# A change to a kernel

A Trainium2 kernel in raw Bass. Each change is traced through the code before it is run; then its result is given, and at the end why.

## The inputs

From the reference program:

~~~python
D_MODEL = 1024
BATCH = 1
SEQ = 1024
DEPTH = 2
N_A_LAYERS = DEPTH // 2
N_B_LAYERS = DEPTH - N_A_LAYERS
HG_HEADS = 8
HG_DK = 128
HG_DV = D_MODEL // HG_HEADS
HG_KEY_WIDTH = HG_HEADS * HG_DK
HG_VAL_WIDTH = HG_HEADS * HG_DV
HG_CHUNK = 64
SWA_Q_HEADS = 16
SWA_KV_HEADS = 4
SWA_GROUP = SWA_Q_HEADS // SWA_KV_HEADS
SWA_HEAD_DIM = 64
SWA_WIDTH = SWA_Q_HEADS * SWA_HEAD_DIM
SWA_KV_WIDTH = SWA_KV_HEADS * SWA_HEAD_DIM
WINDOW = 128
SWA_BLOCK = WINDOW
MEM_TOKENS = 256
MEM_HEADS = 4
MEM_HEAD_DIM = 128
MEM_WIDTH = MEM_HEADS * MEM_HEAD_DIM
ROPE_THETA = 10000.0
NORM_EPS = 1e-6
A_IN_SPLITS = (HG_KEY_WIDTH, HG_KEY_WIDTH, HG_VAL_WIDTH, HG_VAL_WIDTH, MEM_WIDTH, MEM_WIDTH)
B_IN_SPLITS = (SWA_WIDTH, SWA_WIDTH, MEM_WIDTH, MEM_WIDTH)
A_IN_WIDTH = sum(A_IN_SPLITS)
B_IN_WIDTH = sum(B_IN_SPLITS)
A_OUT_WIDTH = HG_VAL_WIDTH + MEM_WIDTH
B_OUT_WIDTH = SWA_WIDTH + MEM_WIDTH
kernel_name = "yoco_hgrn2_swa_sink_memory_trunk"
_drawn_inputs = setup_inputs
def setup_inputs(seed: int = 0) -> dict:
    key = jax.random.key(seed)
    ks = jax.random.split(key, 20)
    def nrm(k, shape, scale):
        return jax.random.normal(k, shape, jnp.float32) * scale
    x = nrm(ks[0], (BATCH, SEQ, D_MODEL), 1.0)
    mem = nrm(ks[1], (BATCH, MEM_TOKENS, D_MODEL), 1.0)
    offsets = jax.random.randint(ks[2], (BATCH, 1), 0, 4096, dtype=jnp.int32)
    positions = offsets + jnp.arange(SEQ, dtype=jnp.int32)[None, :]
    return {
        "x": x,
        "mem": mem,
        "positions": positions,
        "pre_norm_g": 1.0 + nrm(ks[3], (DEPTH, D_MODEL), 0.02),
        "post_norm_g": 1.0 + nrm(ks[4], (DEPTH, D_MODEL), 0.02),
        "mem_norm_g": 1.0 + nrm(ks[5], (DEPTH, D_MODEL), 0.02),
        "w_mem_kv": nrm(ks[6], (DEPTH, D_MODEL, 2 * MEM_WIDTH), D_MODEL ** -0.5),
        "a_w_in": nrm(ks[7], (N_A_LAYERS, D_MODEL, A_IN_WIDTH), D_MODEL ** -0.5),
        "a_lb_logits": nrm(ks[8], (N_A_LAYERS + 1, HG_KEY_WIDTH), 0.5),
        "a_out_norm_g": 1.0 + nrm(ks[9], (N_A_LAYERS, HG_VAL_WIDTH), 0.02),
        "a_w_out": nrm(ks[10], (N_A_LAYERS, A_OUT_WIDTH, D_MODEL), A_OUT_WIDTH ** -0.5),
        "kv_norm_g": 1.0 + nrm(ks[11], (D_MODEL,), 0.02),
        "w_kv_shared": nrm(ks[12], (D_MODEL, 2 * SWA_KV_WIDTH), D_MODEL ** -0.5),
        "b_w_in": nrm(ks[13], (N_B_LAYERS, D_MODEL, B_IN_WIDTH), D_MODEL ** -0.5),
        "b_sinks": nrm(ks[14], (N_B_LAYERS, SWA_Q_HEADS), 0.5),
        "b_w_out": nrm(ks[15], (N_B_LAYERS, B_OUT_WIDTH, D_MODEL), B_OUT_WIDTH ** -0.5),
    }
def setup_inputs(seed=0):
    import zlib
    import numpy as np
    out = dict(_drawn_inputs(seed))
    spreads = {}
    factors = {'mem_norm_g': 7.435, 'a_out_norm_g': 10.677, 'kv_norm_g': 17.197, 'b_sinks': 48.527}
    for name, (base, spread) in spreads.items():
        noise = np.random.default_rng([zlib.crc32(name.encode()), seed]).standard_normal(out[name].shape)
        drawn = base * np.exp(spread * noise) if base else spread * noise
        out[name] = __import__('jax').numpy.asarray(drawn.astype(out[name].dtype))
    for name, factor in factors.items():
        out[name] = (out[name] * factor).astype(out[name].dtype)
    return out
~~~

## The kernel

This version passes the check below. Parts that the changes do not touch are left out, as marked.

~~~python
from contextlib import ExitStack
import numpy as np
import concourse.bass as bass
from concourse import mybir
F32 = mybir.dt.float32
F32R = mybir.dt.float32r
I32 = mybir.dt.int32
U8 = mybir.dt.uint8
ACT = mybir.ActivationFunctionType
ALU = mybir.AluOpType
AX = mybir.AxisListType
P = 128
D = 1024
T = 1024
KB = D // P
HALF = 512
HEADS = 8
CH = T // P
LEVELS = 7
MT = 256
MH = 4
EB = 12
GROUPS = 4
DH = 64
# ... lines 25 to 31 left out
N_AM = N_H + 4 * HEADS
N_AO = N_AM + 4 * MH
N_K = N_AO + KB
# ... lines 35 to 40 stand in the diff
        self.n = base + 4 * stage + i
        self.before = base // 2 + 2 * stage + i // 2
# ... lines 43 to 45 left out
def build(nc, x, mem, positions, pre_g, post_g, mem_g, w_mem, a_w_in, lb_logits, out_g, a_w_out, kv_g,
          w_kv, b_w_in, sinks, b_w_out, c_ident, c_level, c_window, c_freq, h_dram, k_dram, out):
    ctx = ExitStack()
    with ctx:
# ... lines 50 to 60 left out
        X = sb("X", [P, 16, T], F32R)
# ... lines 62 to 73 left out
        out_col = sb("out_col", [P, HEADS])
        lb2 = sb("lb2", [P, 2, HEADS])
        lb = sb("lb", [P, HEADS])
        oml = sb("oml", [P, HEADS])
        lbt = sb("lbt", [P, 2, HEADS])
        freq = sb("freq", [P, 1])
        sink_b = sb("sink_b", [P, 4 * GROUPS])
        eps_c = sb("eps_c", [P, 1])
        ST = sb("ST", [P, 2, P])
        EL = sb("EL", [P, CH])
# ... lines 84 to 99 left out
        PT = ar("PT", 9, [P, T])
# ... lines 101 to 104 left out
        RB0 = PT
# ... lines 106 to 122 left out
        OLO = ar("OLO", 0, [P, 8, T], F32R)
# ... lines 124 to 128 left out
        VALL = ar("VALL", 4, [P, CH, 2 * P])
        VG = ar("VG", 6, [P, CH, DH])
# ... lines 131 to 144 left out
        SC = psum("SC", [P, 2, HALF])
        OB = psum("OB", [P, HALF])
        MB = psum("MB", [P, HALF])
        SCF = SC[:, :, :].rearrange("p a t -> p (a t)")
# ... lines 149 to 163 left out
        s_rb0 = sem("s_rb0")
# ... lines 165 to 194 left out
        s_rnl = sem("s_rnl")
# ... lines 196 to 251 left out
        s_vg = sem("s_vg")
# ... lines 253 to 273 left out
        def _(sp):
            for dst, src in (
# ... lines 276 to 278 left out
                (sink_b[:, :], sinks[0:1, :].to_broadcast([P, 4 * GROUPS])),
# ... lines 280 to 283 left out
            def load(t, src, rows=KB):
                wait(sp, s_wlo, t.n - 1)
                sp.dma_start(w_raw[:, t.slot, 0:rows, :], src).then_inc(s_w_in[t.slot], 16)
            def part(w, at):
                return w[bass.ds(at, 1)].rearrange("a p k c -> (a p) k c")
            def load_head(h):
                for i, which in enumerate((0, 3, 1, 2)):
                    load(Tile(N_H, h, i), part(a_w_in, which * KB + h))
            load_head(0)
            with sp.Fori(1, HEADS) as h:
                load_head(h)
            def load_mem(base, layer, m):
                w, at = (a_w_in, 4 * KB) if layer == 0 else (b_w_in, 2 * KB)
                load(Tile(base, m, 0), part(w, at + MH + m))
                load(Tile(base, m, 1), part(w, at + m))
                load(Tile(base, m, 2), part(w_mem, layer * 2 * MH + m))
                load(Tile(base, m, 3), part(w_mem, layer * 2 * MH + MH + m))
# ... lines 301 to 306 left out
            with sp.Fori(0, MH) as m:
# ... lines 308 to 311 left out
            with sp.Fori(0, GROUPS) as g:
# ... lines 313 to 315 left out
            with sp.Fori(0, MH) as m:
# ... lines 317 to 319 left out
        def _(pe):
            def x_hi(e, half):
                return X[:, e, half * HALF:(half + 1) * HALF]
            def x_lo(e, half):
                return X[:, 8 + e, half * HALF:(half + 1) * HALF]
# ... lines 325 to 333 stand in the diff
                    wh, wl = w_hi[:, t.slot, e, :], w_lo[:, t.slot, e, :]
                    for a, (w, act) in enumerate(((wh, hi), (wh, lo), (wl, hi))):
                        for half in range(2):
                            mm = nc.tensor.matmul(Z[:, t.slot, half * HALF:(half + 1) * HALF], w, act(e, half),
# ... lines 338 to 347 stand in the diff
                    for a, (w, act) in enumerate(((w_hi, MHI), (w_hi, MLO), (w_lo, MHI))):
# ... lines 349 to 351 left out
                for u in between:
# ... lines 353 to 361 left out
            def hgrn_units(r):
                def v_turn(part):
                    def unit():
# ... lines 365 to 372 left out
                    return unit
                def diagonal(part):
# ... lines 375 to 380 stand in the diff
                                                  q_of(r)[:, at:at + P], start=True, stop=True)
                        mm.then_inc(s_diag, 1)
                    return unit
                def level(l):
                    def unit():
                        pe.wait_ge(s_hat, LEVELS * r + l + 1)
                        if l < 2:
                            pe.wait_ge(s_diag_ev, 2 * r + l + 1)
                        else:
                            pe.wait_ge(s_pred, LEVELS * r + l - 1)
                        for c in range(CH):
                            mm = nc.tensor.matmul(SC[:, l % 2, c * 64:(c + 1) * 64], KH[:, l % 2, c * P:(c + 1) * P],
                                                  QH[:, l % 2, c * 64:(c + 1) * 64], start=True, stop=True)
                        mm.then_inc(s_lev, 1)
                    return unit
                def kd_turn(part):
                    def unit():
# ... lines 398 to 406 left out
                    return unit
                def chunk(c):
                    def unit():
# ... lines 410 to 419 left out
                        if c > 0:
                            pe.wait_ge(s_st, (CH - 1) * r + c)
# ... lines 422 to 425 left out
                        if c < CH - 1:
                            nc.tensor.matmul(MB[:, 0:P], KDT[:, c * P:(c + 1) * P], VN[:, c * P:(c + 1) * P],
                                             start=True, stop=True).then_inc(s_stm, 1)
                    return unit
                def norm(part):
                    def unit():
                        pe.wait_ge(s_osq, 2 * r + part + 1)
                        nc.tensor.matmul(SC[:, part, :], ones[:, :], SQ[:, :], start=True, stop=True).then_inc(s_oss, 1)
# ... lines 434 to 443 stand in the diff
            def head_stage(h, units):
                tq, tg, tf, tv = (Tile(N_H, h, i) for i in range(4))
                first = isinstance(h, int) and h == 0
                if not first:
                    pe.wait_ge(s_sg, 10 * h - 3)
                tile(tq, units[0], ready=(lambda e: pe.wait_ge(s_xlo, e + 1)) if first else None)
                if not first:
                    pe.wait_ge(s_tv, h)
                tile(tg, units[1])
                pe.wait_ge(s_silu, 2 * h + 1)
# ... lines 454 to 465 stand in the diff
                    nc.tensor.matmul(MB[:, 0:MT], ones[:, :], MSQ[:, e % 2, :], start=(e == 0), stop=(e == KB - 1))\
                      .then_inc(s_mss, 1)
            def mem_units(layer, m):
                r = MH * layer + m
                def v_turn():
# ... lines 471 to 474 left out
                def scores(j):
                    def unit():
                        if j == 0:
                            pe.wait_ge(s_km, r + 1)
                            pe.wait_ge(s_mq, r + 1)
                        if j >= 2:
                            pe.wait_ge(s_mexp, 4 * r + j - 1)
                        for a in range(2):
                            at = (2 * j + a) * P
                            mm = nc.tensor.matmul(SC[:, j % 2, a * MT:(a + 1) * MT], MQ[:, at:at + P], KM[:, :],
                                                  start=True, stop=True)
                        mm.then_inc(s_msc, 1)
                    return unit
                def turn(j):
                    def unit():
                        pe.wait_ge(s_mpn, 4 * r + j + 1)
                        if j == 0:
                            pe.wait_ge(s_vm, r + 1)
                        else:
                            pe.wait_ge(s_mpt, 4 * r + j)
                        for b in range(2):
                            for a in range(2):
                                mm = nc.tensor.transpose(MB[:, (2 * b + a) * P:(2 * b + a + 1) * P],
                                                         MP[:, j % 2, a, b * P:(b + 1) * P], ident[:, :])
                        mm.then_inc(s_mpT, 1)
                    return unit
                def values(half):
                    def unit():
                        pe.wait_ge(s_mpt, 4 * r + 2 * half + 2)
                        if half == 1:
                            pe.wait_ge(s_mo, 2 * r + 1)
                        for b in range(2):
                            mm = nc.tensor.matmul(OB[:, :], VM[:, b, :], PTM[:, b, half * HALF:(half + 1) * HALF],
                                                  start=(b == 0), stop=(b == 1))
# ... lines 509 to 515 stand in the diff
                first = isinstance(m, int) and m == 0
                if not first:
                    pe.wait_ge(s_km, r)
                tile(tg, units[0])
                if not first:
                    pe.wait_ge(s_tvm, r)
                tile(tq, units[1])
# ... lines 523 to 525 left out
                mem_tile(tk)
                pe.wait_ge(s_mq, r + 1)
# ... lines 528 to 539 stand in the diff
                    if not (isinstance(s, int) and s == 0 and i < 2):
                        pe.wait_ge(s_y, KB * layer + 4 * s + i - 1)
                    tile(t, rows=EB, lo=o_lo, ready=ready)
                def split(e):
                    pe.wait_ge(s_olo, EB * layer + e + 1)
                r = MH * (layer + 1)
# ... lines 546 to 570 left out
            tile(Tile(N_K, 0, 0), ready=lambda e: pe.wait_ge(s_xlo, KB + e + 1))
# ... lines 572 to 586 left out
            def swa_units(r):
                def scores(b):
                    def unit():
# ... lines 590 to 596 stand in the diff
                            lo = P if b == 0 else 0
                            sc = SC[:, p, :].rearrange("q (h k) -> q h k", h=2)
                            mm = nc.tensor.matmul(sc[:, :, lo:2 * P], QR[:, p, b * P:(b + 1) * P],
                                                  KP[:, :, (b - 1) * P + lo:(b + 1) * P], start=True, stop=True)
                            mm.then_inc(s_sc, 1)
                    return unit
                def turn(b, k):
                    def unit():
                        pe.wait_ge(s_spn, CH * r + b + 1)
                        if b:
                            pe.wait_ge(s_spt, 15 * r + 2 * b - 1 + k)
                        for h in range(4):
                            mm = nc.tensor.transpose(MB[:, h * P:(h + 1) * P],
                                                     SM[:, b % 2, (2 * h + k) * P:(2 * h + k + 1) * P], ident[:, :])
                        mm.then_inc(s_spT, 1)
                    return unit
# ... lines 613 to 619 stand in the diff
                            for k in blocks:
                                heads = PTS[:, k, odd:4:2, :]
                                mm = nc.tensor.matmul(OB[odd * DH:(odd + 1) * DH, 0:2 * P],
# ... lines 623 to 637 stand in the diff
                tile(tiles[0], units[0])
                pe.wait_ge(s_rot, 2 + 2 * g) if not (isinstance(g, int) and g == 0) else pe.wait_ge(s_tvs, 2)
                tile(tiles[1], units[1])
# ... lines 641 to 653 stand in the diff
        def _(act):
            A = nc.scalar.activation
            def w_high(t, scaled=None, rows=slice(0, KB), extra=False):
# ... lines 657 to 660 left out
                A(w_hi[:, t.slot, rows, :], w_raw[:, t.slot, rows, :], ACT.Copy).then_inc(s_whi_x if extra else s_whi, 1)
            def sigmoid(z, tmp, steps, at, clamped, clamp_at):
                A(tmp, z, ACT.Exp, scale=-1.0).then_inc(steps, 1)
                act.wait_ge(clamped, clamp_at)
                A(tmp, tmp, ACT.Ln, bias=1.0).then_inc(steps, 1)
                act.wait_ge(steps, at + 2)
                A(tmp, tmp, ACT.Exp, scale=-1.0).then_inc(steps, 1)
# ... lines 668 to 674 left out
            A(lbt[:, :, :], lb2[:, :, :], ACT.Exp).then_inc(s_lb, 1)
# ... lines 676 to 683 stand in the diff
                A(X[:, e, :], XS[:, e % 2, :], ACT.Copy).then_inc(s_xhi, 1)
            def hgrn_steps(r):
# ... lines 686 to 691 left out
                def level(l):
                    half = 1 << l
                    e = E2[:, l % 2, :].rearrange("p (n f i) -> p n f i", f=2, i=half)
                    act.wait_ge(s_dif, 8 * r + l + 1)
                    A(e[:, :, 0, :], e[:, :, 0, :], ACT.Exp, scale=-1.0)
                    A(e[:, :, 1, :], e[:, :, 1, :], ACT.Exp).then_inc(s_dec, 1)
                def q_decay():
                    act.wait_ge(s_hat, LEVELS * r + 6)
                    A(E2[:, 1, :], CUM[:, :], ACT.Exp).then_inc(s_dec, 1)
                    A(EL[:, :], CUM[:, P - 1:T:P], ACT.Exp).then_inc(s_el, 1)
# ... lines 702 to 712 left out
                def inverse(part):
                    act.wait_ge(s_oss, 2 * r + part + 1)
# ... lines 715 to 736 stand in the diff
                    sigmoid(Z[:, 0, :], T1, s_sg, 10 * h, s_clamp, 3 * h + 1)
                if attend:
# ... lines 739 to 752 stand in the diff
                    square(0)
                if project:
# ... lines 755 to 757 left out
                    A(T1, Z[:, 0, :], ACT.Exp, scale=-1.0).then_inc(s_sg, 1)
                    act.wait_ge(s_clamp, 3 * h + 3)
                    A(T2, T1, ACT.Ln, bias=1.0).then_inc(s_sg, 1)
                    act.wait_ge(s_sg, 10 * h + 8)
                    A(T2, T2, ACT.Exp, scale=-1.0).then_inc(s_sg, 1)
                    act.wait_ge(s_k, h + 1)
                    A(T2, T2, ACT.Ln, scale=oml[:, bass.ds(h, 1)], bias=lb[:, bass.ds(h, 1)]).then_inc(s_sg, 1)
                if attend:
# ... lines 766 to 770 left out
            head_stage(0, True, False)
            with act.Fori(1, HEADS) as h:
                head_stage(h, True, True)
            head_stage(HEADS, False, True)
            def mem_prepare(layer):
# ... lines 776 to 781 left out
                A(RBM[:, :], MB[:, 0:MT], ACT.Ln, scale=1.0 / D, bias=eps_c[:, :]).then_inc(s_rbm, 1)
                act.wait_ge(s_rbm, 2 * layer + 1)
                A(RBM[:, :], RBM[:, :], ACT.Exp, scale=-0.5).then_inc(s_rbm, 1)
# ... lines 785 to 787 left out
            def mem_attend(layer, m):
                r = MH * layer + m
# ... lines 790 to 792 left out
                def exps(j):
                    act.wait_ge(s_mneg, 4 * r + j + 1)
                    for a in range(2):
                        e = A(MP[:, j % 2, a, :], SC[:, j % 2, a * MT:(a + 1) * MT], ACT.Exp, scale=MEM_SCALE,
                              bias=sm_neg[:, j % 2, a:a + 1], accum_out=sm_den[:, j % 2, a:a + 1])
                    e.then_inc(s_mexp, 1)
                def p_copy(j):
                    act.wait_ge(s_mpT, 4 * r + j + 1)
                    A(PTM[:, :, j * 2 * P:(j + 1) * 2 * P], MB[:, :], ACT.Copy).then_inc(s_mpt, 1)
                return v_copy, exps, p_copy
            def mem_stage(base, layer, m, project, attend, gain, last=False):
                r = MH * layer + m
                if attend:
                    v_copy, exps, p_copy = mem_attend(layer, m - 1)
                    act.wait_ge(s_mm, Tile(base, m, 0).n)
                    A(TVM[:, :], Z[:, 1, 0:MT], ACT.Copy).then_inc(s_tvm, 1)
                if project:
                    w_high(Tile(base, m, 1), 20 + 2 * m + 2 if gain else None)
                if attend:
                    v_copy()
                    exps(0)
                    exps(1)
                    p_copy(0)
                    exps(2)
                    p_copy(1)
                    exps(3)
                    p_copy(2)
                if project:
# ... lines 821 to 824 left out
                if attend:
                    p_copy(3)
                if project:
# ... lines 828 to 836 left out
            def mem_phase(base, layer):
                mem_prepare(layer)
                gain = layer == 1
                mem_stage(base, layer, 0, True, False, gain)
                with act.Fori(1, MH - gain) as m:
                    mem_stage(base, layer, m, True, True, gain)
                if gain:
                    mem_stage(base, layer, MH - 1, True, True, gain, last=True)
                mem_stage(base, layer, MH, False, True, gain)
            def out_phase(base, layer):
                w_high(Tile(base, 0, 0), rows=slice(KB, EB), extra=True)
                for e in range(EB):
                    if e == 0:
                        wait(act, s_mm, base)
                        if layer == 0:
                            act.wait_ge(s_on, 2 * HEADS)
                        else:
                            act.wait_ge(s_so, CH * GROUPS)
                    if e == KB:
                        act.wait_ge(s_mo, 2 * MH * (layer + 1))
                    A(X[:, e, :], O[:, e, :], ACT.Copy).then_inc(s_ohi, 1)
                def one(s, i, last=False):
                    t = Tile(base, s, i)
                    j = 4 * s + i
                    if not last:
                        w_high(Tile(base, s, i + 1) if i < 3 else Tile(base, s + 1, 0), rows=slice(0, EB))
# ... lines 863 to 866 left out
                    A(O[:, j, :], Z[:, i % 2, :], ACT.Copy, scale=post_col[:, layer, j:j + 1]).then_inc(s_y, 1)
# ... lines 868 to 873 left out
                A(RB[:, :], SCF, ACT.Ln, scale=1.0 / D, bias=eps_c[:, :])\
                    .then_inc(s_rbl, 1)
                act.wait_ge(s_rbl, layer + 1)
                A(RB[:, :], RB[:, :], ACT.Exp, scale=-0.5).then_inc(s_rb, 1)
# ... lines 878 to 885 left out
            A(RB[:, :], SCF, ACT.Ln, scale=1.0 / D, bias=eps_c[:, :])\
                .then_inc(s_rb2l, 1)
            act.wait_ge(s_rb2l, 1)
            A(RB[:, :], RB[:, :], ACT.Exp, scale=-0.5).then_inc(s_rb2, 1)
# ... lines 890 to 910 left out
            def swa_attend(r):
                def exps(b):
                    lo = P if b == 0 else 0
                    sm = SM[:, b % 2, :].rearrange("p (h k) -> p h k", h=4)
                    act.wait_ge(s_sneg, CH * r + b + 1)
                    for h in range(4):
                        A(sm[:, h, lo:], sm[:, h, lo:], ACT.Exp, scale=SWA_SCALE, bias=sm_neg[:, b % 2, h:h + 1],
                          accum_out=sm_den[:, b % 2, h:h + 1])
                    A(sm_snk[:, b % 2, :], sm_snk[:, b % 2, :], ACT.Exp).then_inc(s_sexp, 1)
                def p_copy(b, k):
                    act.wait_ge(s_spT, 15 * r + (2 * b + k if b else 1))
                    if b:
                        act.wait_ge(s_spv, CH * r + b)
                    A(PTS[:, k, :, :], MB[:, :], ACT.Copy).then_inc(s_spt, 1)
                return exps, p_copy
            def swa_stage(g, project, attend):
# ... lines 927 to 940 stand in the diff
                    sigmoid(Z[:, i, :], T1, s_ssg, 6 * g + 3 * i, s_sclamp, 2 * g + i + 1)
                scaled = 4 + 4 * g
# ... lines 943 to 959 stand in the diff
                        act.wait_ge(s_vs, 4)
                    else:
                        act.wait_ge(s_spv, CH * g)
                    A(VG[:, :, :], VALL[:, :, bass.ds(g * DH, DH)], ACT.Copy).then_inc(s_vg, 1)
            swa_stage(0, True, False)
            with act.Fori(1, GROUPS) as g:
                swa_stage(g, True, True)
            swa_stage(GROUPS, False, True)
# ... lines 968 to 970 left out
        def _(dve):
# ... lines 972 to 974 left out
            def w_low(t, rows=slice(0, KB), extra=False):
                dve.wait_ge(s_whi_x if extra else s_whi, (1 + (t.n > N_AO)) if extra else t.n + 1)
                TT(w_lo[:, t.slot, rows, :], w_raw[:, t.slot, rows, :], w_hi[:, t.slot, rows, :].bitcast(F32),
                   ALU.subtract).then_inc(s_wlo_x if extra else s_wlo, 1)
            nc.vector.memset(ones[:, :], 1.0).then_inc(s_memset, 1)
            nc.vector.memset(eps_c[:, :], EPS).then_inc(s_memset, 1)
# ... lines 981 to 989 left out
            dve.wait_ge(s_lbd, 3)
# ... lines 991 to 997 stand in the diff
                dve.wait_ge(s_xhi, e + 1)
                dve.wait_ge(s_xs, e + 1)
                TT(X[:, 8 + e, :], XS[:, e % 2, :], X[:, e, :].bitcast(F32), ALU.subtract).then_inc(s_xlo, 1)
            def clamp(tmp, steps, at, sem_):
                dve.wait_ge(steps, at)
                TS(tmp, tmp, BIG, None, ALU.min).then_inc(sem_, 1)
            def hgrn_steps(r):
                def dif(l):
                    half = 1 << l
                    e = E2[:, l % 2, :].rearrange("p (n b) -> p n b", b=2 * half)
                    c = CUM[:, :].rearrange("p (n b) -> p n b", b=2 * half)
                    if l == 0:
                        dve.wait_ge(s_cum, r + 1)
                    if l >= 2:
                        dve.wait_ge(s_hat, LEVELS * r + l - 1)
                    TT(e, c, c[:, :, half - 1:half].to_broadcast([P, T // (2 * half), 2 * half]), ALU.subtract)\
                        .then_inc(s_dif, 1)
                def dif_end():
                    dve.wait_ge(s_hat, LEVELS * r + LEVELS)
                    c = CUM[:, :].rearrange("p (n b) -> p n b", b=P)
                    TT(E2[:, 0, :].rearrange("p (n b) -> p n b", b=P), c[:, :, P - 1:P].to_broadcast([P, CH, P]), c,
                       ALU.subtract).then_inc(s_dif, 1)
# ... lines 1020 to 1036 left out
                def state(c):
                    dve.wait_ge(s_stm, (CH - 1) * r + c + 1)
                    st = MB[:, 0:P]
                    if c == 0:
                        i = nc.vector.tensor_copy(ST[:, 1, :], st)
                    else:
                        dve.wait_ge(s_el, r + 1)
                        dve.wait_ge(s_st, (CH - 1) * r + c)
                        i = STT(ST[:, (c + 1) % 2, :], ST[:, c % 2, :], EL[:, c:c + 1], st, ALU.mult, ALU.add)
                    i.then_inc(s_st, 1)
                def gate(part):
                    o = O[:, bass.ds(r, 1), part * HALF:(part + 1) * HALF]
                    dve.wait_ge(s_osq, 2 * r + part + 1)
                    STT(o, OB[:, :].unsqueeze(1), out_col[:, bass.ds(r, 1)], o, ALU.mult, ALU.mult).then_inc(s_og, 1)
                return dif, dif_end, diagonal, merge, state, gate
# ... lines 1052 to 1059 stand in the diff
                    diagonal(0)
                    diagonal(1)
                    dif(2)
                    merge(0)
                    dif(3)
                    merge(1)
                if project:
# ... lines 1067 to 1070 left out
                if attend:
                    dif(4)
                    merge(2)
                    dif(5)
# ... lines 1075 to 1080 stand in the diff
                    dve.wait_ge(s_sg, 10 * h + 6)
# ... lines 1082 to 1106 stand in the diff
                head_stage(h, True, True)
            head_stage(HEADS, False, True)
# ... lines 1109 to 1118 left out
            def mem_attend(layer, m):
                r = MH * layer + m
# ... lines 1121 to 1126 left out
                def normalise(j):
                    dve.wait_ge(s_mexp, 4 * r + j + 1)
                    nc.vector.reciprocal(sm_inv[:, j % 2, 0:2], sm_den[:, j % 2, 0:2]).then_inc(s_minv, 1)
                    dve.wait_ge(s_minv, 4 * r + j + 1)
                    for a in range(2):
                        i = TS(MP[:, j % 2, a, :], MP[:, j % 2, a, :], sm_inv[:, j % 2, a:a + 1], None, ALU.mult)
                    i.then_inc(s_mpn, 1)
                def gate(half):
                    dve.wait_ge(s_mpv, 2 * r + half + 1)
                    o = O[:, bass.ds(m + 8, 1), half * HALF:(half + 1) * HALF]
                    TT(o, OB[:, :].unsqueeze(1), o, ALU.mult).then_inc(s_mo, 1)
                return maximum, normalise, gate
            def mem_stage(base, layer, m, project, attend):
                r = MH * layer + m
                if attend:
                    maximum, normalise, gate = mem_attend(layer, m - 1)
                    maximum(0)
                if project:
                    w_low(Tile(base, m, 1))
                if attend:
                    maximum(1)
                    normalise(0)
                    maximum(2)
                    normalise(1)
                    maximum(3)
                    normalise(2)
                if project:
# ... lines 1154 to 1157 left out
                if attend:
                    normalise(3)
                    gate(0)
                    gate(1)
                if project:
# ... lines 1163 to 1192 left out
            def mem_phase(base, layer):
                mem_prepare(layer)
                mem_stage(base, layer, 0, True, False)
                with dve.Fori(1, MH) as m:
                    mem_stage(base, layer, m, True, True)
                mem_stage(base, layer, MH, False, True)
            def out_phase(base, layer):
                w_low(Tile(base, 0, 0), rows=slice(KB, EB), extra=True)
                for e in range(EB):
                    dve.wait_ge(s_ohi, EB * layer + e + 1)
                    lo = X[:, 12 + e, :] if e < 4 else OLO[:, e - 4, :]
                    TT(lo, O[:, e, :], X[:, e, :].bitcast(F32), ALU.subtract).then_inc(s_olo, 1)
                for j in range(1, KB):
                    w_low(Tile(base, j // 4, j % 4), rows=slice(0, EB))
# ... lines 1207 to 1237 left out
            def swa_attend(r):
                def mask(b):
                    lo = P if b == 0 else 0
# ... lines 1241 to 1243 left out
                    for p in range(2):
                        dve.wait_ge(s_sc, 16 * r + 2 * b + p + 1)
                        TT(sm[:, 2 * p:2 * p + 2, lo:], SC[:, p, :].rearrange("p (h k) -> p h k", h=2)[:, :, lo:],
                           bc(window[:, lo:], 2), ALU.add).then_inc(s_msk, 1)
                    dve.wait_ge(s_msk, 16 * r + 2 * b + 2)
                    nc.vector.tensor_reduce(sm_max[:, b % 2, :], sm[:, :, lo:], AX.X, ALU.max).then_inc(s_smax, 1)
                    dve.wait_ge(s_smax, CH * r + b + 1)
                    sink = sink_b[:, bass.ds(4 * r, 4)]
                    STT(sm_max[:, b % 2, :], sm_max[:, b % 2, :], SWA_SCALE, sink, ALU.mult, ALU.max).then_inc(s_sm, 1)
                    dve.wait_ge(s_sm, 2 * (CH * r + b) + 1)
                    TT(sm_snk[:, b % 2, :], sink, sm_max[:, b % 2, :], ALU.subtract).then_inc(s_sm, 1)
                    TS(sm_neg[:, b % 2, :], sm_max[:, b % 2, :], -1.0, None, ALU.mult).then_inc(s_sneg, 1)
                def normalise(b):
                    lo = P if b == 0 else 0
                    sm = SM[:, b % 2, :].rearrange("p (h k) -> p h k", h=4)
                    dve.wait_ge(s_sexp, CH * r + b + 1)
                    TT(sm_den[:, b % 2, :], sm_den[:, b % 2, :], sm_snk[:, b % 2, :], ALU.add).then_inc(s_sden, 1)
                    dve.wait_ge(s_sden, CH * r + b + 1)
                    nc.vector.reciprocal(sm_inv[:, b % 2, :], sm_den[:, b % 2, :]).then_inc(s_sinv, 1)
                    dve.wait_ge(s_sinv, CH * r + b + 1)
                    for h in range(4):
                        i = TS(sm[:, h, lo:], sm[:, h, lo:], sm_inv[:, b % 2, h:h + 1], None, ALU.mult)
                    i.then_inc(s_spn, 1)
                def gate(b):
                    dve.wait_ge(s_spv, CH * r + b + 1)
                    o = O[:, bass.ds(2 * r, 2), b * P:(b + 1) * P]
                    TT(o, OB[:, 0:2 * P].rearrange("p (a t) -> p a t", a=2), o,
                       ALU.mult).then_inc(s_so, 1)
                return mask, normalise, gate
# ... lines 1273 to 1286 stand in the diff
                    TT(O[:, bass.ds(2 * g + i, 1), :], Z[:, i:i + 1, :], T1.unsqueeze(1), ALU.mult).then_inc(s_sgate, 1)
                if attend:
                    dve.wait_ge(s_mm, Tile(N_S, g, 0).n)
                    rotate(1, 2 + 2 * (g - 1) + 1, QR[:, 1, :], RA)
# ... lines 1291 to 1311 stand in the diff
            swa_stage(GROUPS, False, True)
# ... lines 1313 to 1315 left out
        def _(pool):
# ... lines 1317 to 1346 left out
            with pool.Fori(1, HEADS) as r:
                hgrn(r)
            def load_memory(layer):
                if layer == 0:
                    pool.wait_ge(s_on, 2 * HEADS)
                else:
                    pool.wait_ge(s_so, CH * GROUPS)
# ... lines 1354 to 1375 left out
            def scale(t, col):
# ... lines 1377 to 1379 left out
            scale(Tile(N_K, 0, 0), kv_col[:, :])
            pool.dma_start(RTP[:, :], positions.to_broadcast([P, T])).then_inc(s_pos, 16)
            for i in range(1, 4):
                scale(Tile(N_K, 0, i), kv_col[:, :])
            scale(Tile(N_S, 0, 0), pre_col[:, 1, :])
# ... lines 1385 to 1393 left out
            def swa(g, first=False):
                for i in range(1, 4):
                    scale(Tile(N_S, g, i), pre_col[:, 1, :])
                scale(Tile(N_S, g + 1, 0), pre_col[:, 1, :])
# ... lines 1398 to 1405 left out
            with pool.Fori(1, GROUPS) as g:
                swa(g)
            load_memory(1)
            def mem_scale(m):
                scale(Tile(N_BM, m, 1), pre_col[:, 1, :])
                scale(Tile(N_BM, m + 1, 0), pre_col[:, 1, :])
            mem_scale(0)
            with pool.Fori(1, MH - 1) as m:
                mem_scale(m)
            scale(Tile(N_BM, MH - 1, 1), pre_col[:, 1, :])
# ... lines 1416 to 1423 left out
def constants():
    ident = np.eye(P, dtype=np.float32)
    s = np.arange(P)[:, None]
    level = np.zeros((P, LEVELS, CH, P // 2), np.float32)
    for l in range(LEVELS):
        half = 1 << l
        t = np.arange(P).reshape(-1, 2, half)[:, 1, :].reshape(1, -1)
        level[:, l] = ((s // (2 * half) == t // (2 * half)) & (s // half % 2 == 0))[:, None, :]
# ... lines 1432 to 1436 left out
    return {"c_ident": ident, "c_level": level.reshape(P, LEVELS, HALF), "c_window": window, "c_freq": freq}
# ... lines 1438 to 1446 left out
def _layout(i):
    b = i["b_w_in"][0]
    kv = i["w_kv_shared"]
    return [
# ... lines 1451 to 1455 left out
        ("wkv", _tiles(np.concatenate([_rotary(kv[:, :GROUPS * DH]), kv[:, GROUPS * DH:]], 1))),
# ... lines 1457 to 1459 left out
def kernel(**inputs):
# ... lines 1461 to 1464 left out
    for name, a in _layout({n: np.asarray(a) for n, a in inputs.items()}) + list(constants().items()):
        a = np.ascontiguousarray(a)
        arrays[f"in_{name}"] = a
        args.append(nc.dram_tensor(f"in_{name}", a.shape, mybir.dt.from_np(a.dtype), kind="ExternalInput").ap())
    args.append(nc.dram_tensor("h_scratch", (P, KB, T), F32, kind="Internal").ap())
    args.append(nc.dram_tensor("k_scratch", (GROUPS, 2, DH // 2, T), F32, kind="Internal").ap())
    args.append(nc.dram_tensor("out_0", (P, KB, T), F32, kind="ExternalOutput").ap())
# ... lines 1472 to 1474 left out
~~~

## The check

Each version is built for the chip and then run in the instruction-level simulator with its race detector on. The run must end, and the outputs must be finite and agree with the reference within bounds. A version can fail by a data race, a semaphore race, a deadlock, NaN or inf, wrong values, a read of memory that it has not written, or a refusal by the build. The simulator fills memory that was never written with NaN and refuses most reads of bytes that still belong to an earlier tile.

## Change 1, to the kernel above

~~~diff
--- before.py
+++ after.py
@@ -35,6 +35,7 @@
 N_S = N_K + 4
 N_BM = N_S + 4 * GROUPS
 N_BO = N_BM + 4 * MH
+SWA_ROUNDS = (4, 7, 10, 13, 16, 19, 22, 25, 28, 30)
 class Tile:
     def __init__(self, base, stage, i):
         self.slot = i % 2
@@ -325,9 +326,8 @@
             def o_lo(e, half):
                 row = X[:, 12 + e, :] if e < 4 else OLO[:, e - 4, :]
                 return row[:, half * HALF:(half + 1) * HALF]
-            def tile(t, between=(), rows=KB, hi=x_hi, lo=x_lo, ready=None):
+            def tile(t, between=None, rows=KB, hi=x_hi, lo=x_lo, ready=None):
                 wait(pe, s_wlo, t.n + 1)
-                units, done = list(between), 0
                 for e in range(rows):
                     if ready:
                         ready(e)
@@ -338,10 +338,8 @@
                                                   start=(e == 0 and a == 0), stop=(e == rows - 1 and a == 2))
                     if e == rows - 1:
                         mm.then_inc(s_mm, 1)
-                    until = len(units) * (e + 1) // rows
-                    for u in units[done:until]:
+                    for u in (between or {}).get(e, ()):
                         u()
-                    done = until
             def mem_tile(t, between=()):
                 wait(pe, s_wlo, t.n + 1)
                 for e in range(KB):
@@ -375,6 +373,8 @@
                     def unit():
                         pe.wait_ge(s_k, r + 1)
                         pe.wait_ge(s_silu, 2 * r + 1)
+                        if part == 1:
+                            pe.wait_ge(s_rnl, 2 * r + 1)
                         for c in range(4):
                             at = (4 * part + c) * P
                             mm = nc.tensor.matmul(SC[:, part, c * P:(c + 1) * P], KK[:, at:at + P],
@@ -434,10 +434,10 @@
                     return unit
                 v, d, l, kd, c, n = v_turn, diagonal, level, kd_turn, chunk, norm
                 return (
-                    [v(0), d(0), v(1), d(1), l(0), l(1)],
-                    [l(2), l(3), l(4), l(5)],
-                    [l(6), kd(0), kd(1), c(0), c(1), c(2), c(3)],
-                    [c(4), n(0), c(5), c(6), c(7), n(1)],
+                    {0: [d(0)], 1: [d(1)], 3: [v(0)], 4: [l(0)], 5: [v(1)], 6: [l(1)], 7: [l(2)]},
+                    {1: [l(3)], 3: [l(4)], 5: [l(5)], 7: [l(6)]},
+                    {0: [kd(0)], 1: [kd(1)], 2: [c(0)], 3: [c(1)], 4: [c(2)], 5: [c(3)], 7: [c(4), n(0)]},
+                    {1: [c(5)], 3: [c(6)], 4: [c(7)], 7: [n(1)]},
                 )
             def q_of(r):
                 return Q[:, r % 2, :] if isinstance(r, int) else Q[:, bass.ds(r % 2, 1), :].rearrange("p a t -> p (a t)")
@@ -454,12 +454,15 @@
                 tile(tf, units[2])
                 pe.wait_ge(s_silu, 2 * h + 2)
                 tile(tv, units[3])
-            head_stage(0, ((), (), (), ()))
+            def alone(steps):
+                for step in steps:
+                    for e in sorted(step):
+                        for u in step[e]:
+                            u()
+            head_stage(0, (None,) * 4)
             with pe.Fori(1, HEADS) as h:
                 head_stage(h, hgrn_units(h - 1))
-            for step in hgrn_units(HEADS - 1):
-                for u in step:
-                    u()
+            alone(hgrn_units(HEADS - 1))
             def mem_prepare(layer):
                 for e in range(KB):
                     pe.wait_ge(s_msq, KB * layer + e + 1)
@@ -509,7 +512,8 @@
                         mm.then_inc(s_mpv, 1)
                     return unit
                 s, t, v = scores, turn, values
-                return [v_turn, s(0), s(1), t(0), s(2), t(1), s(3), t(2)], [v(0), t(3), v(1)]
+                return ({0: [v_turn], 1: [s(0)], 2: [s(1)], 4: [t(0)], 5: [s(2)], 6: [t(1)], 7: [s(3)]},
+                        {1: [t(2)], 3: [v(0), t(3)], 5: [v(1)]})
             def mem_stage(base, layer, m, units):
                 r = MH * layer + m
                 tg, tq, tk, tv = (Tile(base, m, i) for i in range(4))
@@ -528,12 +532,10 @@
                 mem_tile(tv)
             def mem_phase(base, layer):
                 mem_prepare(layer)
-                mem_stage(base, layer, 0, ((), ()))
+                mem_stage(base, layer, 0, (None, None))
                 with pe.Fori(1, MH) as m:
                     mem_stage(base, layer, m, mem_units(layer, m - 1))
-                for step in mem_units(layer, MH - 1):
-                    for u in step:
-                        u()
+                alone(mem_units(layer, MH - 1))
             def out_phase(base, layer):
                 def one(s, i, ready=None):
                     t = Tile(base, s, i)
@@ -590,7 +592,6 @@
                         if b == 0:
                             pe.wait_ge(s_kp, 16 * 4 * (r + 1))
                             pe.wait_ge(s_rot, 2 + 2 * r + 2)
-                            pe.wait_ge(s_vg, r + 1)
                         for p in range(2):
                             if b:
                                 pe.wait_ge(s_msk, 16 * r + 2 * b + p - 1)
@@ -613,7 +614,9 @@
                 def values(b):
                     def unit():
                         pe.wait_ge(s_spt, 15 * r + 2 * b + 1)
-                        if b:
+                        if b == 0:
+                            pe.wait_ge(s_vg, r + 1)
+                        else:
                             pe.wait_ge(s_so, CH * r + b)
                         blocks = (1,) if b == 0 else (0, 1)
                         for odd in range(2):
@@ -623,15 +626,20 @@
                                                       VG[:, b - 1 + k, :], heads, start=(k == blocks[0]), stop=(k == 1))
                         mm.then_inc(s_spv, 1)
                     return unit
-                units = [scores(0)]
-                for b in range(CH):
-                    if b < CH - 1:
-                        units.append(scores(b + 1))
-                    if b:
-                        units.append(turn(b, 0))
-                    units.append(turn(b, 1))
-                    units.append(values(b))
-                return units[:10], units[10:20], units[20:]
+                steps = [{}, {}, {}, {}]
+                def put(k, unit):
+                    steps[k // KB].setdefault(k % KB, []).append(unit)
+                for i, k in enumerate(SWA_ROUNDS):
+                    b = i - 2
+                    if b > 0:
+                        put(k, turn(b, 0))
+                    if b >= 0:
+                        put(k + 1, turn(b, 1))
+                    if i < CH:
+                        put(k + 1, scores(i))
+                    if b >= 0:
+                        put(min(k + 2, 4 * KB - 1), values(b))
+                return steps
             def swa_stage(g, units):
                 tiles = [Tile(N_S, g, i) for i in range(4)]
                 pe.wait_ge(s_rot, 2 + 2 * g - 1) if not (isinstance(g, int) and g == 0) else pe.wait_ge(s_tvs, 1)
@@ -641,13 +649,11 @@
                 pe.wait_ge(s_sgate, 2 * g + 1)
                 tile(tiles[2], units[2])
                 pe.wait_ge(s_sgate, 2 * g + 2)
-                tile(tiles[3])
-            swa_stage(0, ((), (), ()))
+                tile(tiles[3], units[3])
+            swa_stage(0, (None,) * 4)
             with pe.Fori(1, GROUPS) as g:
                 swa_stage(g, swa_units(g - 1))
-            for step in swa_units(GROUPS - 1):
-                for u in step:
-                    u()
+            alone(swa_units(GROUPS - 1))
             mem_phase(N_BM, 1)
             out_phase(N_BO, 1)
         @block.scalar
@@ -676,8 +682,8 @@
             w_high(Tile(N_H, 0, 0))
             act.wait_ge(s_xss, KB)
             act.wait_ge(s_memset, 2)
-            A(RB0[:, :], SCF, ACT.Ln, scale=1.0 / D, bias=eps_c[:, :]).then_inc(s_rb0, 1)
-            act.wait_ge(s_rb0, 1)
+            A(RB0[:, :], SCF, ACT.Ln, scale=1.0 / D, bias=eps_c[:, :]).then_inc(s_rnl, 1)
+            act.wait_ge(s_rnl, 1)
             A(RB0[:, :], RB0[:, :], ACT.Exp, scale=-0.5).then_inc(s_rb0, 1)
             for e in range(KB):
                 act.wait_ge(s_xs, e + 1)
@@ -715,22 +721,22 @@
                     if part:
                         act.wait_ge(s_on, 2 * r + 1)
                     A(RN[:, :], SC[:, part, :], ACT.Ln, scale=1.0 / P, bias=eps_c[:, :]).then_inc(s_rnl, 1)
-                    act.wait_ge(s_rnl, 2 * r + part + 1)
+                    act.wait_ge(s_rnl, 2 * r + part + 2)
                     A(RN[:, :], RN[:, :], ACT.Exp, scale=-0.5).then_inc(s_rn, 1)
                 return v_out, v_copy, level, q_decay, k_decay, kd_copy, square, inverse
             def head_stage(h, project, attend):
                 tiles = [Tile(N_H, h, i) for i in range(5)]
                 if attend:
                     v_out, v_copy, level, q_decay, k_decay, kd_copy, square, inverse = hgrn_steps(h - 1)
+                    level(0)
                     v_out()
                 if project:
                     w_high(tiles[1])
                 if attend:
-                    level(0)
+                    level(1)
                     v_copy(0)
-                    level(1)
+                    level(2)
                     v_copy(1)
-                    level(2)
                 if project:
                     w_high(tiles[2])
                     act.wait_ge(s_mm, 4 * h + 1)
@@ -739,14 +745,14 @@
                     level(3)
                     level(4)
                     level(5)
+                    level(6)
+                    q_decay()
                 if project:
                     w_high(tiles[3])
                     act.wait_ge(s_mm, 4 * h + 2)
                     act.wait_ge(s_silu, 2 * h + 1)
                     sigmoid(Z[:, 1, :], T1, s_sg, 10 * h + 3, s_clamp, 3 * h + 2)
                 if attend:
-                    level(6)
-                    q_decay()
                     k_decay()
                     kd_copy(0)
                     kd_copy(1)
@@ -927,14 +933,15 @@
                 tiles = [Tile(N_S, g, i) for i in range(4)]
                 if attend:
                     exps, p_copy = swa_attend(g - 1)
-                def blocks(b0, b1):
-                    for b in range(b0, b1):
-                        if b < CH:
-                            exps(b)
-                        if b:
-                            if b > 1:
-                                p_copy(b - 1, 0)
-                            p_copy(b - 1, 1)
+                def rounds(i0, i1):
+                    for i in range(i0, i1):
+                        b = i - 2
+                        if b > 0:
+                            p_copy(b, 0)
+                        if b >= 0:
+                            p_copy(b, 1)
+                        if i < CH:
+                            exps(i)
                 def gate(i):
                     act.wait_ge(s_mm, tiles[i].n + 1)
                     wait(act, s_sgate, 2 * g + i)
@@ -943,17 +950,17 @@
                 if project:
                     w_high(tiles[1], scaled + 2)
                 if attend:
-                    blocks(0, 4)
+                    rounds(0, 1)
                 if project:
                     w_high(tiles[2], scaled + 3)
                     gate(0)
                 if attend:
-                    blocks(4, 6)
+                    rounds(1, 4)
                 if project:
                     w_high(tiles[3], scaled + 4)
                     gate(1)
                 if attend:
-                    blocks(6, 9)
+                    rounds(4, CH + 2)
                 if project:
                     w_high(Tile(N_S, g + 1, 0), scaled + 5)
                     if isinstance(g, int) and g == 0:
@@ -991,7 +998,7 @@
             TT(oml[:, :], lb[:, :], lbt[:, 1, :], ALU.mult).then_inc(s_lb, 1)
             TT(lb[:, :], lb[:, :], lbt[:, 0, :], ALU.mult).then_inc(s_lb, 1)
             w_low(Tile(N_H, 0, 0))
-            dve.wait_ge(s_rb0, 2)
+            dve.wait_ge(s_rb0, 1)
             for e in range(KB):
                 STT(XS[:, e % 2, :], O[:, e, :], pre_col[:, 0, e:e + 1], RB0[:, :], ALU.mult, ALU.mult)\
                     .then_inc(s_xs, 1)
@@ -1052,8 +1059,6 @@
             def head_stage(h, project, attend):
                 if attend:
                     dif, dif_end, diagonal, merge, state, gate = hgrn_steps(h - 1)
-                    dif(0)
-                    dif(1)
                 if project:
                     w_low(Tile(N_H, h, 1))
                 if attend:
@@ -1075,6 +1080,7 @@
                     merge(3)
                     dif(6)
                     merge(4)
+                    dif_end()
                 if project:
                     w_low(Tile(N_H, h, 3))
                     clamp(T1, s_sg, 10 * h + 4, s_clamp)
@@ -1082,25 +1088,34 @@
                     TT(O[:, bass.ds(h, 1), :], Z[:, 1:2, :], T1.unsqueeze(1), ALU.mult).then_inc(s_silu, 1)
                 if attend:
                     merge(5)
-                    dif_end()
                     merge(6)
-                    for c in range(3):
+                    for c in range(4):
                         state(c)
                     gate(0)
                 if project:
                     w_low(Tile(N_H, h + 1, 0))
+                if attend:
+                    state(4)
+                if project:
                     clamp(T1, s_sg, 10 * h + 7, s_clamp)
+                if attend:
+                    state(5)
+                if project:
                     dve.wait_ge(s_sg, 10 * h + 9)
                     dve.wait_ge(s_clamp, 3 * h + 3)
                     STT(KK[:, :], T1, oml[:, bass.ds(h, 1)], T2, ALU.mult, ALU.mult).then_inc(s_k, 1)
+                if attend:
+                    state(6)
+                if project:
                     dve.wait_ge(s_sg, 10 * h + 10)
                     for c in range(CH):
                         i = nc.vector.tensor_tensor_scan(CUM[:, c * P:(c + 1) * P], ones[:, :], T2[:, c * P:(c + 1) * P],
                                                          0.0, ALU.mult, ALU.add)
                     i.then_inc(s_cum, 1)
-                if attend:
-                    for c in range(3, CH - 1):
-                        state(c)
+                    next_dif = hgrn_steps(h)[0]
+                    next_dif(0)
+                    next_dif(1)
+                if attend:
                     gate(1)
             head_stage(0, True, False)
             with dve.Fori(1, HEADS) as h:
@@ -1273,14 +1288,14 @@
             def swa_stage(g, project, attend):
                 if attend:
                     mask, normalise, gate = swa_attend(g - 1)
-                def blocks(b0, b1):
-                    for b in range(b0, b1):
-                        if b < CH:
-                            mask(b)
-                        if 1 <= b <= CH:
-                            normalise(b - 1)
-                        if b >= 2:
-                            gate(b - 2)
+                def rounds(i0, i1):
+                    for i in range(i0, i1):
+                        if 1 <= i <= CH:
+                            normalise(i - 1)
+                        if i < CH:
+                            mask(i)
+                        if i >= 2:
+                            gate(i - 2)
                 def silu(i):
                     clamp(T1, s_ssg, 6 * g + 3 * i + 1, s_sclamp)
                     dve.wait_ge(s_ssg, 6 * g + 3 * i + 3)
@@ -1291,21 +1306,23 @@
                 if project:
                     w_low(Tile(N_S, g, 1))
                 if attend:
-                    blocks(0, 4)
+                    rounds(0, 1)
                 if project:
                     w_low(Tile(N_S, g, 2))
                     silu(0)
                 if attend:
-                    blocks(4, 7)
+                    rounds(1, 4)
                 if project:
                     w_low(Tile(N_S, g, 3))
                     silu(1)
                 if attend:
-                    blocks(7, 10)
+                    rounds(4, CH)
                 if project:
                     w_low(Tile(N_S, g + 1, 0))
                     dve.wait_ge(s_mm, Tile(N_S, g, 2).n + 1)
                     rotate(0, 2 + 2 * g, QR[:, 0, :], RA)
+                if attend:
+                    rounds(CH, CH + 2)
             swa_stage(0, True, False)
             with dve.Fori(1, GROUPS) as g:
                 swa_stage(g, True, True)
~~~

### Trace

1. Hunks in order.
 - `SWA_ROUNDS`: ten integers, build time only.
 - PE `tile`: `between` becomes a dict keyed by `e`.
 - `diagonal(1)`: adds a wait on `s_rnl`; it writes SC bank 1.
 - `hgrn_units`: new placement. d(0), d(1) go before v(0), and l(2) moves into tile 0.
 - `alone`, `mem_units`: the memory turn t(2) moves to the second tile.
 - `swa_units`: four steps. `s_vg` moves from scores(0) to values(0).
 - ACT: the RB0 Ln increments `s_rnl`, not `s_rb0`. `inverse` waits one higher. `level`, `q_decay` move earlier.
 - ACT SWA: `rounds(0,1)`, `rounds(1,4)`, `rounds(4, CH+2)`.
 - DVE: `s_rb0` wait 2 becomes 1. `dif(0)`, `dif(1)` of the next head move into the previous stage. `dif_end` moves earlier, and states are spread.
 - DVE SWA: `rounds(0,1)`, `(1,4)`, `(4,CH)`, then `w_low`, `rotate`, then `rounds(CH, CH+2)`.

2. `s_rb0`, `s_rnl`. The Ln gives `s_rnl`=1 and the Exp gives `s_rb0`=1; DVE waits `s_rb0` 1, so it sees the Exp result. Head r, part p raises `s_rnl` to 2r+p+2, which is what `inverse` waits for. `diagonal(1)` at r=0 waits 1 (SCF read by the RB0 Ln). At r=3 it waits 7, and part 1 of head 2 gives 2·2+1+2=7. The SC bank 1 reader is finished. Closed.

3. Is SC bank 0 free for d(0), now first? Its last reader is `inverse(0)` of the head before. `norm(1)` on PE waits `s_osq` 2r+2 from square(1). If ACT issues inverse(0) before square(1), its Exp's wait on `s_rnl` puts the Ln's completion before square(1). That order stands in left-out lines 766 to 770; open, not counted.

4. Early `dif(0)`, `dif(1)`. `s_dif` counts per head stay dif 0..6 then `dif_end`, eight in all, matching 8r+l+1. They follow the scan, and `dif(0)` waits `s_cum` r+1 for its own head. They overwrite E2 slots 0 and 1 after state(6), which waits `s_stm` 7(h-1)+7. That matmul reads KDT, made from the decayed keys. Whether c(7) reads anything stored in E2 depends on lines left out. Head 7 gets its dif(0), dif(1) at h=7 of the loop, so the final stage lacks nothing.

5. Can the HGRN stage lock? PE in tile 0: d(0), d(1), v(0), l(0), v(1), l(1), l(2).
 - ACT level(0) needs only last stage's dif. level(2) needs dif(2), which needs hat(0), and DVE reaches dif(2) after the two diagonals.
 - l(2) needs merge(0), which DVE issues after dif(2). No cycle.
 - `dif_end` waits `s_hat` 7r+7, so it needs level(6). ACT now issues level(6) before `w_high(tiles[3])`, and DVE issues `dif_end` before `w_low(...,3)`. Both sides moved together.
 - c(4) sits at e=7 of tile 2 and n(0) follows. DVE does state(3), gate(0), then `w_low(h+1,0)`, then state(4). `s_mm` for tile 2 is incremented at e=7 before c(4), so ACT's next w_high and sigmoid can start.
 - state(5) needs c(5), at e=1 of tile 3, whose `s_silu` and low weights are already done. state(6) needs c(6), which needs state(5).
 No lock here.

6. Memory phase. t(2) now waits in tile 1 at e=1. It needs `normalise(2)`, issued by DVE before its next project part, and `s_mpt` 4r+2. Tile 1's weights come before any of this: `w_high(Tile(base,m,1))` precedes v_copy on ACT, and w_low follows maximum(0) on DVE. Then p_copy(2) proceeds. Closed.

7. SWA on PE, from `SWA_ROUNDS`. S0 at 5; S1 at 8; T(0,1), S2 at 11; V0 at 12; T(1,0) at 13; T(1,1), S3 at 14; V1 at 15. Middle, i=5, k=19: T(3,0) at 19, T(3,1), S5 at 20, V3 at 21. End, i=7, k=25: T(5,0) 25, T(5,1), S7 26, V5 27. i=8, k=28: T(6,0) 28, T(6,1) 29, V6 30. i=9, k=30: T(7,0) at 30, T(7,1), V7 at 31. Each turn(b, ·) waits `s_spn` 8r+b+1.

8. First trips, stage g=1, r=0. DVE mask(0) after S0, ACT exps(0). DVE then `w_low(2)`, silu(0), normalise(0), mask(1). ACT has already done w_high(2), gate(0); these need only tile 0. T(0,1) gets `s_spn` 1, and S2 gets mask(1). mask(2) comes after S2, exps(2) after mask(2), then p_copy(1,0) after T(1,0) and V0. gate(0) on DVE follows V0. Through i=3 both sides are aligned: ACT `rounds(1,4)` then w_high(3); DVE `rounds(1,4)` then w_low(3). No cycle.

9. Rounds 4 to 7. DVE does normalise(3..6), mask(4..7), gate(2..5). ACT i=7 does p_copy(5,0), p_copy(5,1), exps(7), with S7 at 26. Tile 3 needs `s_sgate` 2g+2 and w_low(3), both earlier. Fine.

10. Do the last rounds match the split around the next weight? ACT issues `rounds(4, CH + 2)` entirely, i up to 9, and only then `w_high(Tile(N_S, g + 1, 0), scaled + 5)`. DVE issues `rounds(4, CH)`, i up to 7, then `w_low(Tile(N_S, g + 1, 0))`, then the rotate, and only then `rounds(CH, CH + 2)`.
 - normalise(7) is called with i=8 (`normalise(i - 1)`), so it is behind w_low on DVE.
 - w_low begins with `dve.wait_ge(... s_whi, ... t.n + 1)`. The increment reaching that value is `.then_inc(... s_whi, 1)` of w_high for the same tile, behind ACT's rounds.
 - In ACT round i=9, b=7: p_copy(7,0) waits `act.wait_ge(s_spT, 15 * r + (2 * b + k if b else 1))` = 15r+14. Turns per r: T(0,1) is 1, T(1,0) is 2, T(7,0) is 14.
 - T(7,0) on PE waits `pe.wait_ge(s_spn, CH * r + b + 1)` = 8r+8, the eighth normalise: normalise(7).
 The loop is ACT p_copy(7,0), PE turn(7,0), DVE normalise(7), DVE w_low(next), ACT w_high(next), behind p_copy(7,0).

11. Could `s_whi` already hold t.n+1? Tile numbers start at 0 with one w_high each, the out-phase extras use `s_whi_x`, and w_low of tile n waits n+1. With g=1, the highest w_high issued by then is Tile(N_S,1,3), giving N_S+8, while w_low of Tile(N_S,2,0) waits N_S+9. It stays one short. The Trainium skill gives each engine its own instruction stream with the ACT and DVE queues strict FIFO, so DVE cannot take normalise(7) past the w_low wait. The removed lines had `blocks(7, 10)` on DVE before w_low, which included normalise(7); ACT's `blocks(6, 9)` then could finish.

12. Which stage? g=0 has attend False, so no rounds; it passes. g=1, the first trip of the loop, has project and attend both true and stops there. The final `alone` stage is never reached.

13. Weighing. The cycle in step 10 holds on every schedule, from printed lines. The open items in steps 3 and 4 come earlier in the program but rest on lines left out and show no fault. The forecast is that layer A and SWA stage 0 run, then ACT, PE and DVE wait on each other for ever in stage g=1.

Verdict before the run: it deadlocks (chance of passing: 3 in 100).

### Result

The version deadlocked.

~~~text
DeadlockException: Deadlock detected!
simulate(): machine quiescent with 8 timeline(s) still parked — deadlock:
  Core 0: DVE waits for ACT, ACT waits for PE, PE waits for DVE.
  The program has branches, so an instruction said to be still to come may never run.
  Core 0: DVE is stuck at I-6916 (TensorTensor, kernel.py:984): s_whi (Sem113) is 68 and must be >= 69. ACT I-5174 (Activation, kernel.py:667) adds 1 on each pass of its loop, and ACT is stuck in that loop at I-5356; 22 more instructions would add to it.
  Core 0: ACT is stuck at I-5356 (EventSemaphore, just before kernel.py:930): s_spT (Sem227) is 13 and must be >= 14. PE I-2897 (Matmult, kernel.py:610) adds 1 on each pass of its loop, and PE is stuck in that loop at I-3223; 29 more instructions would add to it.
  Core 0: PE is stuck at I-3223 (EventSemaphore, just before kernel.py:610): s_spn (Sem226) is 7 and must be >= 8. DVE I-6619 (TensorScalarPtr, kernel.py:1280) adds 1 on each pass of its loop, and DVE is stuck in that loop at I-6916; 15 more instructions would add to it.
  Core 0: SP is stuck at I-7872 (FusedRegOps, just before kernel.py:287): s_wlo (Sem114) is 68 and must be >= 69. DVE I-6557 (TensorTensor, kernel.py:984) adds 1 on each pass of its loop, and DVE is stuck in that loop at I-6916; 18 more instructions would add to it.
  Core 0: PL is stuck at I-7717 (TensorTensor, kernel.py:1396): s_w_in0 (Sem110) is 560 and must be >= 576. SP I-311 (DMACopy, kernel.py:287) adds 
~~~

## Trying a fix

Step 10 found this cycle. DVE's `s_whi` 68 against 69 is `w_low` of `Tile(N_S, 2, 0)`; ACT's `s_spT` 13 against 14 is `p_copy(7, 0)`; PE's `s_spn` 7 against 8 is `turn(7, 0)`. The repair must put `normalise(7)` ahead of that `w_low`.

~~~diff
--- before.py
+++ after.py
@@ -1317,11 +1317,9 @@
                     silu(1)
                 if attend:
-                    rounds(4, CH)
+                    rounds(4, CH + 2)
                 if project:
                     w_low(Tile(N_S, g + 1, 0))
                     dve.wait_ge(s_mm, Tile(N_S, g, 2).n + 1)
                     rotate(0, 2 + 2 * g, QR[:, 0, :], RA)
-                if attend:
-                    rounds(CH, CH + 2)
             swa_stage(0, True, False)
             with dve.Fori(1, GROUPS) as g:
~~~

DVE now issues `normalise(7)`, `gate(6)` and `gate(7)` before `w_low`, so `turn(7, 0)`, `p_copy(7, 0)` and then `w_high` can follow. `gate(7)` waits only for `values(7)` in tile 3, whose low weights are already made. No count changes, and the rotate again follows the last gate as before the change. A race or wrong value in the later program may still be hidden, but the printed waits show none, so passing is likely. Chance of passing: 84 in 100.

The patched version passed the check.

The pass confirms that the cycle is gone and that no other fault shows in the simulator; on a chip the patched version was not run. The patch cures the deadlock with more order than needed: with ACT's order kept, only `normalise(7)` had to precede `w_low`, yet `gate(6)` and `gate(7)` now do too. It gives up the change's DVE `w_low` and `rotate` ahead of the last two rounds. The try's sentence that the repair must put `normalise(7)` ahead of that `w_low` is too strict. Issuing ACT's `w_high` for the next tile before `p_copy(7, 0)` would also break the cycle of step 10 and could keep that order; lines 657 to 660 of `w_high` are left out.

## Why change 1 failed

The deciding rule is that an engine which stops at a wait issues nothing behind it. It rests on the code's waits and on the Trainium skill's overview: each engine has its own instruction stream, and engines meet only at semaphores. Before the change DVE's `blocks(7, 10)`, with `normalise(7)`, stood ahead of that `w_low`. A chip would hang too; this was not run.

The trace in hindsight. The forecast was right. Step 10 decided it, and steps 11 and 12 gave the counts and the stage that the message bears out. Step 8 is wrong that ACT's `w_high(2)` and `gate(0)` "need only tile 0": the `sigmoid` in `gate(0)` also waits on `s_sclamp`, which DVE's `clamp` in `silu(0)` raises. DVE issues that `clamp` before `normalise(0)`, so the forecast does not change. Steps 3 and 4 left two doubts resting on left-out lines: the order of `inverse(0)` and `square(1)`, and whether `c(7)` reads E2. The patched version keeps both placements and passed the simulator, so neither fails there; for a chip they remain not run.

To carry over. When work is reordered on one engine, compare the orders of all the engines that it meets: if a wait stands ahead of some work on one engine, the increment that the wait needs must not stand, on another engine, behind a wait that needs that work, directly or through further engines. Here the wait is in `w_low`, the work is `normalise(7)`, and the increment of `w_high` stood behind `p_copy(7, 0)`.
